# A change to a kernel

A Trainium2 kernel in raw Bass. Each change is traced through the code before it is run; then its result is given, and at the end why.

## The inputs

From the reference program:

~~~python
D_MODEL = 1024
BATCH = 1
SEQ = 256
DEPTH = 1
HEAD_DIM = 64
N_HEADS_NA = 8
N_HEADS_DIL = 8
D_NA = N_HEADS_NA * HEAD_DIM
D_DIL = N_HEADS_DIL * HEAD_DIM
D_MIX = D_NA + D_DIL
GRID_W = 64
NA_ROWS_MAX = 8
NA_COLS = 16
DIL_CONFIGS = ((128, 1), (512, 4), (2048, 16))
Q_BLOCK = 128
PEER_HEADS = 8
PEER_NKEYS = 128
PEER_N = PEER_NKEYS * PEER_NKEYS
PEER_DKEY = 256
PEER_TOPK = 16
PEER_TOKEN_BLOCK = 128
EPS = 1e-6
DEPTH_2 = 2
D_MIX_2 = D_MODEL
GLA_HEADS = 4
GLA_DK = 64
GLA_DV = 128
GLA_WIDTH = GLA_HEADS * GLA_DV
GLA_KEY_WIDTH = GLA_HEADS * GLA_DK
GLA_GATE_RANK = 16
GLA_GATE_TEMP = 16.0
GLA_CHUNK = 64
MLA_HEADS = 4
MLA_NOPE = 128
MLA_ROPE = 64
MLA_QK = MLA_NOPE + MLA_ROPE
MLA_DV = 128
MLA_WIDTH = MLA_HEADS * MLA_DV
MLA_Q_RANK = 256
MLA_KV_RANK = 128
ROPE_THETA = 10000.0
IN_SPLITS = (GLA_KEY_WIDTH, GLA_KEY_WIDTH, GLA_WIDTH, GLA_GATE_RANK, GLA_WIDTH,
             MLA_Q_RANK, MLA_KV_RANK, MLA_ROPE, MLA_WIDTH)
D_IN = sum(IN_SPLITS)
def setup_inputs(seed=0):
    out = dict(first_inputs(seed))
    for name, value in second_inputs(seed + 1).items():
        if name != "x":
            out[name + "_2"] = value
    return out
def setup_inputs(seed=0):
    import zlib
    import numpy as np
    out = dict(_drawn_inputs(seed))
    spreads = {}
    factors = {'norm1_g': 2.939,
     'out_norm_na_g': 3.858,
     'out_norm_dil_g': 3.702,
     'b_gla_gate_2': 8.0,
     'gla_norm_g_2': 4.926,
     'mla_q_norm_g_2': 8.0,
     'mla_kv_norm_g_2': 8.0,
     'q_head_g_2': 8.0,
     'k_head_g_2': 8.0}
    for name, (base, spread) in spreads.items():
        noise = np.random.default_rng([zlib.crc32(name.encode()), seed]).standard_normal(out[name].shape)
        drawn = base * np.exp(spread * noise) if base else spread * noise
        out[name] = __import__('jax').numpy.asarray(drawn.astype(out[name].dtype))
    for name, factor in factors.items():
        out[name] = (out[name] * factor).astype(out[name].dtype)
    return out
~~~

## The kernel

This version passes the check below. Parts that the changes do not touch are left out, as marked.

~~~python
from contextlib import ExitStack
import numpy as np
import concourse.bass as bass
from concourse import mybir
ALU = mybir.AluOpType
ACT = mybir.ActivationFunctionType
F32 = mybir.dt.float32
BF16 = mybir.dt.bfloat16
U32 = mybir.dt.uint32
I32 = mybir.dt.int32
AX = mybir.AxisListType
P = 128
S = 256
NT = S // P
D = 1024
KD = D // P
EPS = 1e-6
NEG = 1e30
HD = 64
NH = 16
GRID_W = 64
ROWS = S // GRID_W
RPB_R, RPB_C = 15, 31
PH = 8
NKEY = 128
TOPK = 16
SLOTS = PH * TOPK
GROUP = 8
NG = NT * SLOTS // GROUP
PIECES = NT * PH // 2
GPP = NG // PIECES
LAYERS = 2
GH, GDK, GDV, GCH = 4, 64, 128, 64
GATE_TEMP = 16.0
MH, NOPE, ROPE, MDV = 4, 128, 64, 128
QK = NOPE + ROPE
QR, KVR = 256, 128
D_IN = 2512
LR = 16
O_V, O_LR, O_GG, O_C, O_MG = 512, 1024, 1040, 1552, 2000
CW = QR + KVR + ROPE
CONST = {}
# ... lines 43 to 47 left out
NCONST = _at
def shape_constants():
    c = np.zeros((P, NCONST), np.float32)
    def put(name, value):
        a, b = CONST[name]
        c[:, a:b] = value
# ... lines 54 to 67 left out
    d = np.abs(q - k)
    count = (d <= 64).astype(int) + (d % 4 == 0) + (d % 16 == 0)
    logc = np.log(np.maximum(count, 1).astype(np.float64))
    slopes = 2.0 ** (-(np.arange(8) + 1.0))
# ... lines 72 to 74 left out
class Banks:
    def __init__(self):
        self.uses = [0] * 8
        self.jobs = {}
        self.next = 0
        self.base = None
    def plan(self, name, bank=None):
        if bank is None:
            bank, self.next = self.next, (self.next + 1) % 6
        self.jobs[name] = (bank, self.uses[bank], self.base is not None)
        self.uses[bank] += 1
    def start_layer(self):
        self.base = list(self.uses)
    def end_layer(self):
        self.per_layer = [u - b for u, b in zip(self.uses, self.base)]
    def before(self, name, layer):
        bank, n, in_layer = self.jobs[name]
        return bank, (layer * self.per_layer[bank] + n if in_layer else n)
ADA = [2, 3, 0, 1] + list(range(4, 12))
# ... lines 94 to 125 left out
def router_schedule():
    return [("pq", 0), ("sc", 0, 0), ("pq", 1), ("pq", 2), ("pq", 3)] + [
        ("sc", t, ch) for ch in range(4) for t in range(NT) if (t, ch) != (0, 0)]
def y_schedule():
    out = [("ada", 10), ("oT", 1)]
    for t in range(NT):
        out += [("half", ch, t, 1) for ch in range(2)]
    return out
def mla_schedule():
    out = []
    for h in range(MH + 2):
        if h < MH:
            out.append(("ms", h))
        if 1 <= h <= MH:
            out.append(("mPT", h - 1))
        if h >= 2:
            out.append(("mPV", h - 2))
        if h == MH:
            out.append(("cT2", 0))
    return out
def plan_banks():
# ... lines 147 to 172 left out
        elif kind in ("nab", "ada", "S", "PT"):
# ... lines 174 to 180 left out
    for job in router_schedule():
        if job[0] == "pq":
            if job[1] == 0:
                for t in range(NT):
# ... lines 185 to 251 left out
class Chain:
    def __init__(self, eng, sem):
        self.eng, self.sem, self.n, self.turn = eng, sem, 0, None
    def step(self, ins):
        ins.then_inc(self.sem, 1)
        self.n += 1
    def wait(self):
        self.eng.wait_ge(self.sem, self.n if self.turn is None else self.turn * self.per + self.n)
    def link(self, ins):
        self.step(ins)
        self.wait()
    def loop(self, turn, per):
        self.turn, self.per, self.from_ = turn, per, self.n
    def end_loop(self, turns):
        assert self.n - self.from_ == self.per, (self.n - self.from_, self.per)
        self.n, self.turn = self.from_ + self.per * turns, None
def program(nc, x, c, ada_w, ada_b, norm1_g, w_in, na_rpb, out_norm_na_g, out_norm_dil_g, w_out, norm2_g,
            peer_wq, peer_subkeys, peer_u, peer_v, final_g, positions_2, norm_g_2, w_in_2, w_gla_gate_up_2,
            b_gla_gate_2, gla_norm_g_2, mla_q_norm_g_2, w_uq_2, mla_kv_norm_g_2, w_ukv_2, q_head_g_2,
            k_head_g_2, w_out_2, shape_const, dil_bias_const, out):
    ctx = ExitStack()
    with ctx:
        def sb(name, shape, dt=F32):
            return ctx.enter_context(nc.sbuf_tensor(name, shape, dt))
        def sem(name):
            return ctx.enter_context(nc.semaphore(name))
        banks = plan_banks()
        bank = [ctx.enter_context(nc.psum_tensor(f"bank{i}", [P, 512], F32)) for i in range(8)]
        wring = sb("wring", [P, 4, 4096])
        xrow = sb("xrow", [P, NT, D])
        hrow = sb("hrow", [P, NT, D])
        hT = sb("hT", [P, KD, S])
        modb = sb("modb", [P, 6, D])
        gains = sb("gains", [P, 3, D])
        R = sb("R", [P, 16384])
        vec_rows = sb("vec_rows", [24, P])
        vec = sb("vec", [P, 24])
        gain1 = sb("gain1", [P, KD])
        shift1 = sb("shift1", [P, KD])
        start = sb("start", [P, 640])
        pT = sb("pT", [P, 2, 512])
        const = sb("const", [P, NCONST - 640])
        skrow = sb("skrow", [P, 2, P])
        skT = sb("skT", [P, 2, P])
        ids = sb("ids", [P, NT * SLOTS], U32)
        gates = sb("gates", [P, NT * SLOTS])
        rope = sb("rope", [P, NT, 2, ROPE // 2])
        small = sb("small", [P, 256])
        def region(at, *shape, dt=F32):
            n = int(np.prod(shape))
            v = R[:, at:at + n] if dt == F32 else R[:, at:at + n].bitcast(dt)
            names = "abcd"[:len(shape)]
            return v if len(shape) == 1 else v.rearrange(
                f"p ({' '.join(names)}) -> p {' '.join(names)}", **dict(zip(names[1:], shape[1:])))
        kept = ["ident", "segment", "same_chunk", "causal", "inv_freq", "iota"]
        at_const, where = 0, {}
        for name in kept:
            a, b = CONST[name]
            where[name] = const[:, at_const:at_const + b - a]
            at_const += b - a
        ident, segment, causal, inv_freq, iota = (where[n] for n in ("ident", "segment", "causal", "inv_freq", "iota"))
        same_chunk = where["same_chunk"].bitcast(U32)
        first_sums = region(0, 4, 2, 512)
        ada_sum = [modb[:, 0, 0:512], modb[:, 0, 512:1024], modb[:, 1, 512:1024]]
        junk1 = modb[:, 1, 0:512].bitcast(BF16)
        bias = region(0, NH, NT, S)
        qkT = region(8192, 16, S)
        vrow = region(12288, NT, D)
        flip = start[:, 0:P]
        na_window = start[:, P:640].rearrange("p (t s) -> p t s", t=NT)
        na_raw = [hrow[:, :, :].rearrange("p a b -> p (a b)").rearrange("p (h s) -> p h s", h=8), region(14336, 8, S)]
# ... lines 323 to 325 left out
        pqT = region(0, 16, S)
        scores = region(4096, PIECES, 4, NKEY)
        one_piece = region(8192, 4, NKEY)
        cand = region(8704, 2, TOPK * TOPK)
        hit = region(9216, 4, TOPK, TOPK)
        top_v = region(10240, 2, 2, TOPK)
        top_i = region(10304, 2, 2, TOPK, dt=U32)
        best_v = region(10368, 2, TOPK)
        best_j = region(10400, 2, TOPK, dt=U32)
        best_ab = region(10432, 2, 2, TOPK, dt=U32)
        picked = region(10496, 2, 2, TOPK)
        shifted = region(10560, 2, TOPK)
        ytmp = region(14336, 2, 512)
        urow = wring[:, 0:2, :].rearrange("p a (b d) -> p (a b) d", d=D)
        vgat = wring[:, 2:4, :].rearrange("p a (b d) -> p (a b) d", d=D)
        diag = hT[:, :, :].rearrange("p a b -> p (a b)").rearrange("p (s m) -> p s m", m=P)
        zeros = pT[:, 0, 0:P]
        ones = gates[:, 0:P]
        M = modb[:, :, :].rearrange("p a b -> p (a b)")
        def mod_region(at, *shape):
            n = int(np.prod(shape))
            names = "abcd"[:len(shape)]
            return M[:, at:at + n].rearrange(
                f"p ({' '.join(names)}) -> p {' '.join(names)}", **dict(zip(names[1:], shape[1:])))
# ... lines 350 to 370 left out
        knT = region(9088, MH, S)
        qrT = region(10112, 2, S)
        krT = region(10624, 2, S)
        mT = region(11136, 2, 384)
        mE = region(11904, 2, 384)
        mPT = pT[:, :, 0:384]
        silu_g = region(12672, NT, 512)
        silu_m = region(13696, NT, 512)
        wide = region(14720, 768)
        kpe = region(15488, NT, ROPE)
        kpr = region(15616, NT, ROPE)
        gains2 = gains[:, 1:3, :].rearrange("p a b -> p (a b)")
        g_in, g_gla, g_q, g_kv = gains2[:, 0:1024], gains2[:, 1024:1152], gains2[:, 1152:1408], gains2[:, 1408:1536]
        g_qh, g_kh = gains2[:, 1536:1728], gains2[:, 1728:1920]
        def col(a, n=1):
            return small[:, a:a + n]
        cT, csil = col(0, 8), col(8, 8)
        ss, rstd = col(16, 16), col(32, 16)
        accmin = col(48, 4)
        rsum = small[:, 56:88].rearrange("p (t h) -> p t h", t=NT)
        rinv = small[:, 88:104].rearrange("p (t h) -> p t h", t=NT)
        bgate = col(104, 2)
        posf = col(106, 2)
        posi = small[:, 108:110].bitcast(I32)
        a8 = small[:, 112:128].rearrange("p (b s) -> p b s", b=2)
        g8 = small[:, 128:144].rearrange("p (b s) -> p b s", b=2)
        w8 = small[:, 144:160].rearrange("p (b s) -> p b s", b=2)
        idu = small[:, 160:176].bitcast(U32).rearrange("p (b s) -> p b s", b=2)
        idv = small[:, 176:192].bitcast(U32).rearrange("p (b s) -> p b s", b=2)
        decay = small[:, 192:200].rearrange("p (a c) -> p a c", a=2)
        ssh, rstdh = col(200, 24), col(224, 24)
        eps = col(248)
        minus_half = col(249)
        gsum = small[:, 208:224]
        ssg = col(240, 8)
        w_landed = [sem(f"w_landed{i}") for i in range(4)]
        bank_full = [sem(f"bank_full{i}") for i in range(8)]
        bank_free = [sem(f"bank_free{i}") for i in range(8)]
        x_landed, c_landed, const_landed, gains_landed = sem("x_landed"), sem("c_landed"), sem("const_landed"), sem("gains_landed")
        ident_landed, vec_landed = sem("ident_landed"), sem("vec_landed")
        first_half_landed = [sem(f"first_half_landed{i}") for i in range(4)]
        hT_modulated = sem("hT_modulated")
        squares_ready = sem("squares_ready")
        inv_rms_ready = sem("inv_rms_ready")
        heads_ready = sem("heads_ready")
        adab_landed, rpb_landed, dil_landed, sk_landed = sem("adab_landed"), sem("rpb_landed"), sem("dil_landed"), sem("sk_landed")
        fing_landed, gains2_landed = sem("fing_landed"), sem("gains2_landed")
        act_step, dve_step, pool_step = sem("act_step"), sem("dve_step"), sem("pool_step")
        consts_set = sem("consts_set")
        silu_ready = sem("silu_ready")
        ada_summed = sem("ada_summed")
        ang_ready = sem("ang_ready")
        rope_ready = sem("rope_ready")
        rstd_ready = sem("rstd_ready")
        rows_ready = sem("rows_ready")
        masked_ready = sem("masked_ready")
# ... lines 427 to 430 left out
        gate_exp = sem("gate_exp")
        ids_ready = sem("ids_ready")
        u_landed = [sem(f"u_landed{i}") for i in range(GROUP)]
        v_landed = [sem(f"v_landed{i}") for i in range(GROUP)]
        u_free = sem("u_free")
        gelu_ready = sem("gelu_ready")
# ... lines 437 to 447 left out
        def claim(pe, job, l=None):
            b, n = banks.before(job, l)
            if l is not None or n > 0:
                pe.wait_ge(bank_free[b], n)
            return bank[b]
        def full(ins, job):
            ins.then_inc(bank_full[banks.jobs[job][0]], 1)
        def await_full(eng, job, l=None):
            b, n = banks.before(job, l)
            eng.wait_ge(bank_full[b], n + 1)
            return bank[b]
        def free(ins, job):
            ins.then_inc(bank_free[banks.jobs[job][0]], 1)
        def drained(eng, job, l=None):
            b, n = banks.before(job, l)
            eng.wait_ge(bank_free[b], n + 1)
        def wait_alone(eng):
            eng.sem_inc(waits_passed, 1)
        def quad(ap):
            return ap.rearrange("p (a b) -> p a b", a=4)
        def chunk_dram(w, l, a, b):
            return w[l, :, a:b].rearrange("(k p) n -> p k n", p=P)
        W1 = []
        for job in ([("ada", i) for i in range(4)]
                    + [("qk", 0, 1), ("qk", 1, 1), ("ada", 4), ("v", 2, 1), ("qk", 3, 1), ("ada", 5), ("ada", 6),
                       ("qk", 4, 1), ("ada", 7), ("v", 5, 1), ("ada", 8), ("ada", 9), ("y", 0, 1), ("y", 1, 1),
                       ("pq", 0, 1), ("ada", 10), ("ada", 11), ("pq", 1, 1), ("pq", 2, 1), ("pq", 3, 1)]):
            w = {"ada": ada_w, "qk": w_in, "v": w_in, "y": w_out, "pq": peer_wq}[job[0]]
            W1.append((w, 512 * (ADA[job[1]] if job[0] == "ada" else job[1]), job))
        W1_AT = {job: n for n, (_, _, job) in enumerate(W1)}
        CPL = 8
        W1_USES = len(W1) // 4
        def slot512(n):
            return wring[:, n % 4, :].rearrange("p (k m) -> p k m", k=KD)
        def weights1(pe, job):
            n = W1_AT[job]
            pe.wait_ge(w_landed[n % 4], 16 * (n // 4 + 1))
            return slot512(n)
        DMAS2 = [1, 2, 1, 2, 1, 1, 1, 1]
        def landed2(eng, n, l):
            s = n % 4
            per = 16 * (DMAS2[s] + DMAS2[s + 4])
            here = 16 * sum(DMAS2[j] for j in range(s, n + 1, 4))
            eng.wait_ge(w_landed[s], l * per + 16 * W1_USES + here)
            return wring[:, s, :]
# ... lines 493 to 495 left out
        def _(sp):
# ... lines 497 to 508 left out
            def layer_chunk(n, l):
                dst, s = wring[:, n % 4, :], w_landed[n % 4]
                if n == 3:
                    sp.dma_start(dst[:, 0:1536].rearrange("p (k m) -> p k m", k=2),
                                 w_uq_2[l].rearrange("(k p) n -> p k n", p=P)).then_inc(s, 16)
                    sp.dma_start(dst[:, 1536:2560], w_ukv_2[l]).then_inc(s, 16)
                elif n == 1:
                    d = dst.rearrange("p (k m) -> p k m", k=KD)
                    sp.dma_start(d[:, :, 0:LR], chunk_dram(w_in_2, l, O_LR, O_LR + LR)).then_inc(s, 16)
                    sp.dma_start(d[:, :, LR:LR + CW], chunk_dram(w_in_2, l, O_C, O_C + CW)).then_inc(s, 16)
                else:
                    w, a = {0: (w_in_2, 0), 2: (w_in_2, O_V), 4: (w_in_2, O_GG), 5: (w_in_2, O_MG),
                            6: (w_out_2, 0), 7: (w_out_2, 512)}[n]
                    sp.dma_start(dst.rearrange("p (k m) -> p k m", k=KD), chunk_dram(w, l, a, a + 512)).then_inc(s, 16)
            sp.wait_ge(u_free, NG * GROUP)
            sp.wait_ge(v_free, NG * GROUP - 6)
            for n in range(4):
                if n == 2:
                    sp.wait_ge(v_free, NG * GROUP)
                layer_chunk(n, 0)
            with sp.Fori(0, LAYERS - 1) as l:
                for n in range(4, CPL):
                    await_full(sp, LAST2[n - 4], l)
# ... lines 532 to 542 left out
        def _(pool):
# ... lines 544 to 549 left out
            for t in range(NT):
                for g in range(2):
                    drained(pool, ("xT", t, g))
            for r in range(ROWS):
                pb, qt = 64 * (r % 2), r // 2
                for kr in range(ROWS):
                    src = bass.AP(na_rpb.tensor, (kr - r + 7) * RPB_C - 48, [[1, 64], [RPB_R * RPB_C, 8], [1, 64]])
                    pool.dma_start(na_raw[qt][pb:pb + 64, :, kr * GRID_W:(kr + 1) * GRID_W], src).then_inc(rpb_landed, 16)
            for i in range(2):
                await_full(pool, ("adac", i))
            pool.dma_start(gains[:, 0, :], final_g.partition_broadcast(P)).then_inc(fing_landed, 16)
            pool.dma_start(bias[:, 8:16, :, :].rearrange("p h t s -> p (h t s)"), dil_bias_const).then_inc(dil_landed, 16)
            pool.dma_start(gains[:, 2, 0:512], out_norm_na_g[0].partition_broadcast(P)).then_inc(gains_landed, 16)
            pool.dma_start(gains[:, 2, 512:1024], out_norm_dil_g[0].partition_broadcast(P)).then_inc(gains_landed, 16)
            pool.dma_start(gains[:, 1, :], norm2_g[0].partition_broadcast(P)).then_inc(gains_landed, 16)
            pool.dma_start(skrow[:, :, :], peer_subkeys[0].rearrange("s n d -> n s d")).then_inc(sk_landed, 16)
            def load_gains(l):
                at = 0
                for g, n in ((norm_g_2, 1024), (gla_norm_g_2, 128), (mla_q_norm_g_2, 256), (mla_kv_norm_g_2, 128),
                             (q_head_g_2, QK), (k_head_g_2, QK)):
                    pool.dma_start(gains2[:, at:at + n], g[l].partition_broadcast(P)).then_inc(gains2_landed, 16)
                    at += n
                pool.dma_start(bgate, b_gla_gate_2[l].rearrange("(a p) -> p a", p=P), allow_slow_non_contiguous=True).then_inc(gains2_landed, 16)
                pool.dma_start(up[0:LR, :, :], w_gla_gate_up_2[l].rearrange("k (a m) -> k a m", a=2)).then_inc(gains2_landed, 16)
            def gather(dst, table, index, landed):
                wait_alone(pool)
                pool.indirect_dma_start(dst, None, table, bass.IndirectOffsetOnAxis(index, 0)).then_inc(landed, 16)
            def stage_ids(dst, n):
                wait_alone(pool)
                chain.link(pool.tensor_copy(dst, ids[:, bass.ds(n * GROUP, GROUP)] if not isinstance(n, int)
                                            else ids[:, n * GROUP:(n + 1) * GROUP]))
            def u_rows(n, s, b, first=False):
                if not first:
                    pool.wait_ge(u_free, (n - 1) * GROUP + s + 1)
                gather(urow[:, s, :], peer_u[0], idu[:, b, s:s + 1], u_landed[s])
            def v_rows(n, s, b, first=False):
                if not first:
                    pool.wait_ge(v_free, (n - 1) * GROUP + s + 1)
                gather(vgat[:, s, :], peer_v[0], idv[:, b, s:s + 1], v_landed[s])
            def piece(n, k, first=False, last=False):
                for b in range(GPP):
                    more = not (last and b == GPP - 1)
                    if more:
                        if b == GPP - 1:
                            pool.wait_ge(ids_ready, k + 2)
                        stage_ids(idu[:, (b + 1) % 2, :], n + b + 1)
                    stage_ids(idv[:, b % 2, :], n + b)
                    for s in range(GROUP):
                        if more:
                            u_rows(n + b + 1, s, (b + 1) % 2)
                        if first and b == 0 and s % (GROUP // 2) == 0:
                            await_full(pool, ("pq", 2 + s // (GROUP // 2), 1))
                        v_rows(n + b, s, b % 2, first and b == 0)
            def inverse_rms(n, *norms):
                pool.wait_ge(squares_ready, n)
                wait_alone(pool)
                for sums, _, dim in norms:
                    chain.step(pool.tensor_scalar(sums, sums, 1.0 / dim, EPS, ALU.mult, ALU.add))
                chain.wait()
                wait_alone(pool)
                for sums, dst, _ in norms:
                    chain.step(pool.tensor_tensor(dst, sums, minus_half.to_broadcast([P, sums.shape[-1]]), ALU.pow))
                chain.wait()
                pool.sem_inc(inv_rms_ready, 1)
            for g in range(2):
                inverse_rms(g + 1, (ss[:, 2 * g:2 * g + 2], rstd[:, 2 * g:2 * g + 2], 512))
            for t in range(NT):
                inverse_rms(3 + t, (ss[:, t:t + 1], rstd[:, t:t + 1], D))
            pool.wait_ge(rows_ready, 4 * NT)
            load_gains(0)
            pool.wait_ge(ids_ready, 1)
            stage_ids(idu[:, 0, :], 0)
            for s in range(GROUP):
                if s == 0:
                    pool.wait_ge(ada_summed, 12)
                if s == GROUP // 2:
                    await_full(pool, ("pq", 1, 1))
                u_rows(0, s, 0, first=True)
            piece(0, 0, first=True)
            with pool.Fori(1, PIECES - 1) as k:
                chain.loop(k - 1, 2 * GPP)
                piece(k * GPP, k)
                chain.end_loop(PIECES - 2)
            piece(NG - GPP, PIECES - 1, last=True)
            inverse_rms(5, (ss[:, 1:2], rstd[:, 1:2], D))
            def layer(l, last=False):
                inverse_rms(l * 5 + 6, (ss[:, 5:6], rstd[:, 5:6], D))
                inverse_rms(l * 5 + 7, (ss[:, 6:8], rstd[:, 6:8], QR), (ss[:, 8:10], rstd[:, 8:10], KVR))
                inverse_rms(l * 5 + 8, (ssh[:, 0:16], rstdh[:, 0:16], QK))
                inverse_rms(l * 5 + 9, (ssg, ssg, GDV))
                if not last:
                    pool.wait_ge(gains2_used, l + 1)
                    load_gains(l + 1)
                    inverse_rms(l * 5 + 10, (ss[:, 4:5], rstd[:, 4:5], D))
            for l in range(LAYERS):
                layer(l, l == LAYERS - 1)
        @block.scalar
        def _(act):
            chain = Chain(act, act_step)
            act.dma_start(cT, c[0].rearrange("(k p) -> p k", p=P), allow_slow_non_contiguous=True).then_inc(c_landed, 16)
            a, b = CONST["ident"]
            act.dma_start(ident, shape_const[:, a:b]).then_inc(ident_landed, 16)
            act.dma_start(xrow[:, :, :], x[0].rearrange("(t p) d -> p t d", p=P)).then_inc(x_landed, 16)
            act.dma_start(vec_rows[0:16, :], ada_b[0, 0:2 * D].rearrange("(k p) -> k p", p=P)).then_inc(vec_landed, 16)
            act.dma_start(vec_rows[16:24, :], norm1_g[0].rearrange("(k p) -> k p", p=P)).then_inc(vec_landed, 16)
            for name in kept[1:]:
                a, b = CONST[name]
                act.dma_start(where[name], shape_const[:, a:b]).then_inc(const_landed, 16)
            a, b = CONST["flip"]
            act.dma_start(flip, shape_const[:, a:b]).then_inc(const_landed, 16)
            a, b = CONST["na_window"]
            act.dma_start(na_window.rearrange("p t s -> p (t s)"), shape_const[:, a:b]).then_inc(const_landed, 16)
            act.dma_start(posi, positions_2[0].rearrange("(t p) -> p t", p=P), allow_slow_non_contiguous=True).then_inc(const_landed, 16)
            def squares(srcs, cols, junk=junk1):
                for src, i in zip(srcs, cols):
                    w = int(np.prod(src.shape[1:]))
                    chain.link(act.activation(junk[:, 0:w], src, ACT.Square, accum_out=ss[:, i:i + 1]))
                act.sem_inc(squares_ready, 1)
            def rms(srcs, dim, cols, junk=junk1):
                for src, i in zip(srcs, cols):
                    w = int(np.prod(src.shape[1:]))
                    chain.link(act.activation(junk[:, 0:w], src, ACT.Square, accum_out=ss[:, i:i + 1]))
                a, b = cols[0], cols[-1] + 1
                chain.link(act.activation(ss[:, a:b], ss[:, a:b], ACT.Ln, scale=1.0 / dim, bias=eps))
                act.activation(rstd[:, a:b], ss[:, a:b], ACT.Exp, scale=-0.5).then_inc(rstd_ready, 1)
# ... lines 675 to 679 left out
            def evac_T(kind, l=None, tiles=range(NT), groups=range(2)):
                for t in tiles:
                    for g in groups:
                        pb = await_full(act, (kind, t, g), l)
                        free(act.activation(hT[:, 4 * g:4 * g + 4, t * P:(t + 1) * P], quad(pb[:, :]), ACT.Copy), (kind, t, g))
            def ada_out(i):
                n = ADA[i]
                pb = await_full(act, ("ada", i))
                free(act.activation(modb[:, n // 2, (n % 2) * 512:(n % 2 + 1) * 512], pb[:, :], ACT.Copy), ("ada", i))
# ... lines 689 to 692 left out
            def evac_qk(n, j):
                pb = await_full(act, ("qk", n, j))
                i = {0: 0, 1: 4, 3: 8, 4: 12}[n] + 2 * j
                free(act.activation(qkT[:, i:i + 2, :].rearrange("p a b -> p (a b)"), pb[:, :], ACT.Copy,
                                    scale=-HD ** -0.5 if n in (0, 3) else 1.0), ("qk", n, j))
            def evac_v(n, t):
                pb = await_full(act, ("v", n, t))
                a = 0 if n == 2 else 512
                free(act.activation(vrow[:, t, a:a + 512], pb[:, :], ACT.Copy), ("v", n, t))
            def norm_heads(g):
                act.wait_ge(heads_ready, g + 1)
                squares([hrow[:, t, g * 512:(g + 1) * 512] for t in range(NT)], [2 * g, 2 * g + 1])
            def evac_oT(g):
                for t in range(NT):
                    pb = await_full(act, ("oT", t, g))
                    free(act.activation(hT[:, 4 * g:4 * g + 4, t * P:(t + 1) * P], quad(pb[:, :]), ACT.Copy), ("oT", t, g))
            for job in front_schedule():
# ... lines 710 to 713 left out
                elif kind == "v":
                    for t in range(NT):
                        evac_v(h, t)
                elif kind == "block" and job[2] % 2 == 1:
                    evac_qk(h, job[2] // 2)
                elif kind == "v tile":
# ... lines 720 to 742 left out
            def exponentials_of_gates(k):
                act.wait_ge(softmax_shift, k + 1)
                wait_alone(act)
                act.activation(shifted, shifted, ACT.Exp).then_inc(gate_exp, 1)
            def peer_group(n, b, first=False):
                act.wait_ge(u_free, (n + 1) * GROUP)
                act.activation(g8[:, b, :], a8[:, b, :], ACT.Gelu).then_inc(gelu_ready, 1)
                act.wait_ge(weights_ready, n + 1)
                for s in range(GROUP):
                    if not first:
                        act.wait_ge(v_free, (n - 2) * GROUP + s + 1)
                    act.activation(diag[:, b * GROUP + s, :], ident, ACT.Copy, scale=w8[:, b, s:s + 1]).then_inc(diag_ready, 1)
            for job in router_schedule():
                if job[0] == "pq":
                    ch = job[1]
                    for j in range(2):
                        pb = await_full(act, ("pq", ch, j))
                        i = 4 * ch + 2 * j
                        free(act.activation(pqT[:, i:i + 2, :].rearrange("p a b -> p (a b)"), pb[:, :], ACT.Copy), ("pq", ch, j))
                        if (ch, j) == (3, 1):
                            peer_group(0, 0, first=True)
                    if ch == 1:
                        exponentials_of_gates(0)
                else:
                    _, t, g = job
                    pb = await_full(act, job)
                    free(act.activation(scores[:, 4 * t + g, :, :].rearrange("p a b -> p (a b)"), pb[:, :], ACT.Copy), job)
            def piece(k, first=False, last=False):
                for b in range(GPP):
                    if not (first and b == 0):
                        peer_group(k * GPP + b, b % 2, first and b < 2)
                    if b == (2 if first else 1) and not last:
                        exponentials_of_gates(k + 1)
            def norm_after(t):
                act.wait_ge(x_ready, NT + 2 * t + 1)
                if t == 0:
                    rms([xrow[:, t, :]], D, [t])
                else:
                    squares([xrow[:, t, :]], [t])
            piece(0, first=True)
            with act.Fori(1, PIECES // NT) as k:
                piece(k)
            piece(PIECES // NT)
            norm_after(0)
            act.wait_ge(x_ready, NT + 2)
            rms([xrow[:, 0, :]], D, [4])
            with act.Fori(PIECES // NT + 1, PIECES - 1) as k:
                piece(k)
            piece(PIECES - 1, last=True)
            evac_T("zT", 0, [0])
            norm_after(1)
            def layer(l, last=False):
                act.wait_ge(x_ready, l * NT + NT * 3)
                squares([xrow[:, 1, :]], [5], junk)
                evac_T("zT", l, [1])
                for t in range(NT):
# ... lines 799 to 802 left out
                    if t == 0:
                        for j in range(2):
                            pb = await_full(act, ("gqk", j), l)
                            dst = (gqT, gkT)[j]
                            free(act.activation(dst.rearrange("p a b -> p (a b)"), pb[:, :], ACT.Copy,
                                                scale=GDK ** -0.5 if j == 0 else 1.0), ("gqk", j))
                pb = await_full(act, ("lr",), l)
# ... lines 810 to 816 left out
                def values(t):
                    pb = await_full(act, ("gv", t), l)
                    free(act.activation(gv[:, t, :], pb[:, :], ACT.Copy), ("gv", t))
# ... lines 820 to 828 left out
                def decays():
                    act.wait_ge(dve_to_act, l * 2 + 1)
                    act.activation(eb.rearrange("p a b -> p (a b)"), bcum.rearrange("p a b -> p (a b)"), ACT.Exp,
                                   scale=1.0 / GATE_TEMP).then_inc(exp_gate, 1)
                    act.activation(ki.rearrange("p a b -> p (a b)"), bcum.rearrange("p a b -> p (a b)"), ACT.Exp,
                                   scale=-1.0 / GATE_TEMP).then_inc(exp_gate, 1)
                    act.wait_ge(dve_to_act, l * 2 + 2)
                    act.activation(ke.rearrange("p a b -> p (a b)"), ke.rearrange("p a b -> p (a b)"), ACT.Exp,
                                   scale=1.0 / GATE_TEMP).then_inc(exp_gate, 1)
# ... lines 838 to 864 left out
                values(1)
                for kind, dst in (("gg", silu_g), ("mg", silu_m)):
                    for t in range(NT):
                        pb = await_full(act, (kind, t), l)
                        free(act.activation(dst[:, t, :], pb[:, :], ACT.Silu), (kind, t))
                        if kind == "mg" and t == 0:
                            for odd in range(2):
                                pb = await_full(act, ("go", odd), l)
# ... lines 873 to 878 left out
                for t in range(NT):
                    for kind, dst in (("qnT", qnT), ("knT", knT)):
                        pb = await_full(act, (kind, t), l)
                        free(act.activation(dst[:, :, t * P:(t + 1) * P], quad(pb[:, :]), ACT.Copy), (kind, t))
                for kind, dst in (("qrT",  qrT), ("krT", krT)):
                    pb = await_full(act, (kind,), l)
                    free(act.activation(dst.rearrange("p a b -> p (a b)"), pb[:, :], ACT.Copy), (kind,))
# ... lines 886 to 907 left out
        def _(pe):
            def transpose_tile(kind, t, rows_before, l=None):
                pe.wait_ge(rows_ready, rows_before + t + 1)
                for g in range(2):
                    pb = claim(pe, (kind, t, g), l)
                    for j in range(4):
                        a = (4 * g + j) * P
                        last = pe.transpose(pb[:, j * P:(j + 1) * P], hrow[:, t, a:a + P], ident)
                    full(last, (kind, t, g))
            def tile_products(kind, jobs, w, t, l=None):
                for g in range(2):
                    drained(pe, (kind, t, g), l)
                for j, job in enumerate(jobs):
                    pb = claim(pe, job, l) if t == 0 else bank[banks.jobs[job][0]]
                    for i in range(2):
                        a, o = (2 * j + i) * P, i * S + t * P
                        for k in range(KD):
                            last = pe.matmul(pb[:, o:o + P], w[:, k, a:a + P], hT[:, k, t * P:(t + 1) * P],
                                             start=k == 0, stop=k == KD - 1)
                    if t == NT - 1:
                        full(last, job)
            def rows_product(job, w, n, t, l=None, k0=0, wcol=0):
                pb = claim(pe, job, l)
                for k in range(KD):
                    last = pe.matmul(pb[:, 0:n], hT[:, k, t * P:(t + 1) * P], w[:, k, wcol:wcol + n], start=k == 0, stop=k == KD - 1)
                full(last, job)
            def columns_block(job, w, j, i, modulated=False):
                pb = claim(pe, job) if i == 0 else bank[banks.jobs[job][0]]
                a = (2 * j + i) * P
                for k in range(KD):
                    if modulated and i == 0:
                        pe.wait_ge(hT_modulated, k + 1)
                    last = pe.matmul(pb[:, i * S:(i + 1) * S], w[:, k, a:a + P], hT[:, k, :], start=k == 0, stop=k == KD - 1)
                if i == 1:
                    full(last, job)
            def columns_product(job, w, j, modulated=False):
                for i in range(2):
                    columns_block(job, w, j, i, modulated)
            def ada(i):
                pe.wait_ge(ada_summed, i + 1)
                pb = claim(pe, ("ada", i))
                full(pe.matmul(pb[:, :], ones, ada_sum[i % 3], start=True, stop=True), ("ada", i))
# ... lines 950 to 965 left out
            def neighbourhood_rows(n):
                pe.wait_ge(rpb_landed, 16 * ROWS * ROWS)
                pb = claim(pe, ("nab", n))
                qt, part = n // 4, n % 4
                full(pe.matmul(pb[:, :], flip, na_raw[qt][:, 2 * part:2 * part + 2, :].rearrange("p a b -> p (a b)"),
                               start=True, stop=True), ("nab", n))
            def output_half(ch, t, half):
                if ch == 0:
                    drained(pe, ("oT", t, half))
                y = ("y", ch, t)
                w = weights1(pe, ("y", ch, 1))
                pb = claim(pe, y) if half == 0 else bank[banks.jobs[y][0]]
                for k in range(4 * half, 4 * half + 4):
                    last = pe.matmul(pb[:, :], hT[:, k, t * P:(t + 1) * P], w[:, k, :], start=k == 0, stop=k == KD - 1)
                if half == 1:
                    full(last, y)
            def scores_of(h):
                if h % 8 == 0:
                    for ch in ((0, 1) if h == 0 else (3, 4)):
                        for j in range(2):
                            drained(pe, ("qk", ch, j))
                qi, ki_ = (h // 2, 4 + h // 2) if h < 8 else (8 + (h - 8) // 2, 12 + (h - 8) // 2)
                p0 = HD * (h % 2)
                pb = claim(pe, ("S", h))
                for qt in range(NT):
                    last = pe.matmul(pb[:, qt * S:(qt + 1) * S], qkT[p0:p0 + HD, qi, qt * P:(qt + 1) * P],
                                     qkT[p0:p0 + HD, ki_, :], start=True, stop=True)
                full(last, ("S", h))
            def transpose_probs(h):
                pe.wait_ge(exp_ready, 2 * h + 2)
                pb = claim(pe, ("PT", h))
                for qt in range(NT):
                    for kt in range(NT):
                        a = (2 * qt + kt) * P
                        last = pe.transpose(pb[:, a:a + P], Em[:, h % 2, qt, kt * P:(kt + 1) * P], ident)
                full(last, ("PT", h))
# ... lines 1002 to 1017 left out
            def transpose_heads(g):
                for t in range(NT):
                    pe.wait_ge(rows_ready, NT * (g + 1) + t + 1)
                    pb = claim(pe, ("oT", t, g))
                    for j in range(4):
                        a = (4 * g + j) * P
                        last = pe.transpose(pb[:, j * P:(j + 1) * P], hrow[:, t, a:a + P], ident)
                    full(last, ("oT", t, g))
# ... lines 1026 to 1061 left out
            def transpose_subkeys():
                pe.wait_ge(sk_landed, 16)
                pb = claim(pe, ("skT",))
                for s in range(2):
                    last = pe.transpose(pb[:, s * P:(s + 1) * P], skrow[:, s, :], ident)
                full(last, ("skT",))
# ... lines 1068 to 1093 left out
            def peer_group(n, b, t):
                pb = [bank[banks.jobs[("peer", t, half)][0]] for half in range(2)]
                for s in range(GROUP):
                    pe.wait_ge(v_landed[s], 16 * (n + 1) if isinstance(n, int) else n * 16 + 16)
                    pe.wait_ge(diag_ready, n * GROUP + s + 1)
                    for half in range(2):
                        last = pe.matmul(pb[half][:, :], diag[:, b * GROUP + s, :], vgat[:, s, half * 512:(half + 1) * 512],
                                         start=False, stop=False, skip_group_check=True)
                    last.then_inc(v_free, 1)
            pe.wait_ge(ids_ready, 1)
            for t in range(NT):
                for half in range(2):
# ... lines 1106 to 1218 left out
                def transpose_context(t, g):
                    pb = claim(pe, ("cT2", t, g), l)
                    for j in range(4):
                        a = (4 * g + j) * P
                        last = pe.transpose(pb[:, j * P:(j + 1) * P], hrow[:, t, a:a + P], ident)
                    full(last, ("cT2", t, g))
# ... lines 1225 to 1272 left out
        def _(dve):
            chain = Chain(dve, dve_step)
            def bc(ap, *shape):
                return ap.to_broadcast([P, *shape])
# ... lines 1277 to 1296 left out
            def fold_gain(s, g):
                chain.link(dve.scalar_tensor_tensor(modb[:, s, :], modb[:, s, :], 1.0, gains[:, g, :], ALU.add, ALU.mult))
# ... lines 1299 to 1357 left out
            PI = float(np.nextafter(np.float32(np.pi), np.float32(0)))
            dve.tensor_scalar(rf, rf, PI, -PI, ALU.min, ALU.max).then_inc(ang_ready, 1)
            def neighbourhood_bias(i):
                qt, part = i // 4, i % 4
                pb = await_full(dve, ("nab", i))
                free(dve.tensor_tensor(bias[:, 2 * part:2 * part + 2, qt, :], bc(na_window[:, qt, :].unsqueeze(1), 2, S),
                                       pb[:, :].rearrange("p (a b) -> p a b", a=2), ALU.subtract), ("nab", i))
            def normalize(g):
                dve.wait_ge(exp_ready, 2 * (8 * g + 8))
                chain.link(dve.reciprocal(rinv, rsum[:, :, 8 * g:8 * g + 8]))
                for qt in range(NT):
                    pb = await_full(dve, ("O", g, qt))
                    free(dve.tensor_tensor(hrow[:, qt, g * 512:(g + 1) * 512].rearrange("p (h d) -> p h d", h=8),
                                           pb[:, :].rearrange("p (h d) -> p h d", h=8),
                                           bc(rinv[:, qt, :].unsqueeze(2), 8, HD), ALU.mult), ("O", g, qt))
                for qt in range(NT):
                    drained(dve, ("O", g, qt))
                dve.sem_inc(heads_ready, 1)
            def scale_heads(g):
                dve.wait_ge(inv_rms_ready, 1 + g)
                for t in range(NT):
                    a, i = slice(g * 512, (g + 1) * 512), 2 * g + t
                    dve.scalar_tensor_tensor(hrow[:, t, a], hrow[:, t, a], rstd[:, i:i + 1], gains[:, 2, a],
                                             ALU.mult, ALU.mult).then_inc(rows_ready, 1)
# ... lines 1382 to 1422 left out
            def add_gated(job, gate, ch, t, i, ready=None):
                pb = await_full(dve, job)
                a = slice(ch * 512, (ch + 1) * 512)
                free(dve.tensor_tensor(ytmp[:, i, :], pb[:, :], modb[:, gate, a], ALU.mult), job)
                drained(dve, job)
                ins = dve.tensor_tensor(xrow[:, t, a], xrow[:, t, a], ytmp[:, i, :], ALU.add)
                if ready is None:
                    chain.link(ins)
                else:
                    ins.then_inc(ready, 1)
# ... lines 1433 to 1435 left out
            def modulated(t):
                dve.wait_ge(x_ready, t + 1)
                dve.wait_ge(inv_rms_ready, 3 + t)
                chain.link(dve.scalar_tensor_tensor(hrow[:, t, :], xrow[:, t, :], rstd[:, t:t + 1], modb[:, 4, :], ALU.mult, ALU.mult))
                dve.tensor_tensor(hrow[:, t, :], hrow[:, t, :], modb[:, 3, :], ALU.add).then_inc(rows_ready, 1)
# ... lines 1441 to 1447 left out
            def steps_done():
                chain.wait()
                if chain.turn is not None:
                    wait_alone(dve)
# ... lines 1452 to 1467 left out
            def best_halves(k):
                chain.wait()
                chain.link(dve.tensor_copy(one_piece.rearrange("p a b -> p (a b)"),
                                           scores[:, bass.ds(k, 1), :, :].rearrange("p o a b -> p (o a b)")))
                top16([(one_piece[:, j, :], top_v[:, j // 2, j % 2, :], top_i[:, j // 2, j % 2, :]) for j in range(4)])
            def best_pairs(k):
                chain.wait()
                chain.link(dve.tensor_tensor(cand.rearrange("p h (a b) -> p h a b", a=TOPK),
                                             bc(top_v[:, :, 0, :].unsqueeze(3), 2, TOPK, TOPK),
                                             bc(top_v[:, :, 1, :].unsqueeze(2), 2, TOPK, TOPK), ALU.add))
                top16([(cand[:, h, :], best_v[:, h, :], best_j[:, h, :]) for h in range(2)])
                chain.wait()
                chain.step(dve.tensor_tensor(shifted, best_v, bc(best_v[:, :, 0:1], 2, TOPK), ALU.subtract))
                chain.wait()
                dve.sem_inc(softmax_shift, 1)
                chain.step(dve.tensor_scalar(best_ab[:, :, 0, :], best_j, 4, None, ALU.logical_shift_right))
                chain.step(dve.tensor_scalar(best_ab[:, :, 1, :], best_j, 15, None, ALU.bitwise_and))
# ... lines 1485 to 1508 left out
            def peer_group(n, b, t):
                for s in range(GROUP):
                    dve.wait_ge(u_landed[s], n * 16 + 16)
                    dve.tensor_tensor_reduce(urow[:, s, :], urow[:, s, :], hrow[:, t, :], 1.0, 0.0, ALU.mult, ALU.add,
                                             a8[:, b, s:s + 1]).then_inc(u_free, 1)
                dve.wait_ge(gelu_ready, n + 1)
                dve.tensor_tensor(w8[:, b, :], g8[:, b, :], gates[:, bass.ds(n * GROUP, GROUP)], ALU.mult).then_inc(weights_ready, 1)
            dve.wait_ge(rows_ready, 4 * NT)
            def piece(k, t, next_piece, first=False):
                steps = {0: [best_halves], 1: [best_pairs], 2: [experts_and_gates]}
                if first:
                    steps = {1: [best_halves], 2: [best_pairs, experts_and_gates]}
                for b in range(GPP):
                    peer_group(k * GPP + b, b % 2, t)
                    for step in steps.get(b, []) if next_piece else []:
                        for job in router_schedule():
                            if job[0] == "sc" and step is best_halves:
                                drained(dve, job)
                        step(k + 1)
                if next_piece:
                    chain.wait()
            def after_peer(t):
                for part in range(2):
                    add_gated(("peer", t, part), 5, part, t, part, x_ready if part == 1 else None)
                dve.wait_ge(fing_landed, 16)
                dve.wait_ge(x_ready, NT + 2 * t + 1)
                if t == 0:
                    dve.wait_ge(rstd_ready, 2)
                else:
                    dve.wait_ge(inv_rms_ready, 5)
                dve.scalar_tensor_tensor(xrow[:, t, :], xrow[:, t, :], rstd[:, t:t + 1], gains[:, 0, :],
                                         ALU.mult, ALU.mult).then_inc(x_ready, 1)
            def layer_norm(l, t, rms_count, x_count):
                dve.wait_ge(gains2_landed, l * 128 + 128)
                if rms_count is None:
                    dve.wait_ge(rstd_ready, 3)
                else:
                    dve.wait_ge(inv_rms_ready, rms_count)
                dve.wait_ge(x_ready, x_count)
                dve.scalar_tensor_tensor(hrow[:, t, :], xrow[:, t, :], rstd[:, 4 + t:5 + t], g_in, ALU.mult, ALU.mult)\
                    .then_inc(rows_ready, 1)
# ... lines 1550 to 1564 left out
            def layer(l, last=False):
# ... lines 1566 to 1608 left out
                HR = ROPE // 2
# ... lines 1610 to 1730 left out
_INS = ["x", "c", "ada_w", "ada_b", "norm1_g", "w_in", "na_rpb", "out_norm_na_g", "out_norm_dil_g", "w_out", "norm2_g",
# ... lines 1732 to 1734 left out
def kernel(**inputs):
# ... lines 1736 to 1739 left out
    for name in _INS:
        a = np.ascontiguousarray(inputs[name])
        arrays[f"in_{name}"] = a
        args.append(nc.dram_tensor(f"in_{name}", a.shape, mybir.dt.from_np(a.dtype), kind="ExternalInput").ap())
    for name, a in zip(("shape_const", "dil_bias_const"), shape_constants()):
        arrays[name] = a
        args.append(nc.dram_tensor(name, a.shape, mybir.dt.from_np(a.dtype), kind="ExternalInput").ap())
    args.append(nc.dram_tensor("out_0", (1, S, D), F32, kind="ExternalOutput").ap())
# ... lines 1748 to 1751 left out
~~~

## The check

Each version is built for the chip and then run in the instruction-level simulator with its race detector on. The run must end, and the outputs must be finite and agree with the reference within bounds. A version can fail by a data race, a semaphore race, a deadlock, NaN or inf, wrong values, a read of memory that it has not written, or a refusal by the build. The simulator fills memory that was never written with NaN and refuses most reads of bytes that still belong to an earlier tile.

## Change 1, to the kernel above

~~~diff
--- before.py
+++ after.py
@@ -395,8 +395,6 @@
         a8 = small[:, 112:128].rearrange("p (b s) -> p b s", b=2)
         g8 = small[:, 128:144].rearrange("p (b s) -> p b s", b=2)
         w8 = small[:, 144:160].rearrange("p (b s) -> p b s", b=2)
-        idu = small[:, 160:176].bitcast(U32).rearrange("p (b s) -> p b s", b=2)
-        idv = small[:, 176:192].bitcast(U32).rearrange("p (b s) -> p b s", b=2)
         decay = small[:, 192:200].rearrange("p (a c) -> p a c", a=2)
         ssh, rstdh = col(200, 24), col(224, 24)
         eps = col(248)
@@ -574,32 +572,27 @@
             def gather(dst, table, index, landed):
                 wait_alone(pool)
                 pool.indirect_dma_start(dst, None, table, bass.IndirectOffsetOnAxis(index, 0)).then_inc(landed, 16)
-            def stage_ids(dst, n):
-                wait_alone(pool)
-                chain.link(pool.tensor_copy(dst, ids[:, bass.ds(n * GROUP, GROUP)] if not isinstance(n, int)
-                                            else ids[:, n * GROUP:(n + 1) * GROUP]))
-            def u_rows(n, s, b, first=False):
+            def u_rows(n, s, first=False):
                 if not first:
                     pool.wait_ge(u_free, (n - 1) * GROUP + s + 1)
-                gather(urow[:, s, :], peer_u[0], idu[:, b, s:s + 1], u_landed[s])
-            def v_rows(n, s, b, first=False):
-                if not first:
+                i = n * GROUP + s
+                gather(urow[:, s, :], peer_u[0], ids[:, i:i + 1], u_landed[s])
+            def v_rows(n, s):
+                if n > 0:
                     pool.wait_ge(v_free, (n - 1) * GROUP + s + 1)
-                gather(vgat[:, s, :], peer_v[0], idv[:, b, s:s + 1], v_landed[s])
-            def piece(n, k, first=False, last=False):
-                for b in range(GPP):
-                    more = not (last and b == GPP - 1)
-                    if more:
-                        if b == GPP - 1:
-                            pool.wait_ge(ids_ready, k + 2)
-                        stage_ids(idu[:, (b + 1) % 2, :], n + b + 1)
-                    stage_ids(idv[:, b % 2, :], n + b)
+                elif s % (GROUP // 2) == 0:
+                    await_full(pool, ("pq", 2 + s // (GROUP // 2), 1))
+                i = n * GROUP + s
+                gather(vgat[:, s, :], peer_v[0], ids[:, i:i + 1], v_landed[s])
+            def piece(k):
+                for n in range(k * GPP, (k + 1) * GPP):
+                    ahead = n + 1
+                    if ahead < NG and ahead % GPP == 0:
+                        pool.wait_ge(ids_ready, ahead // GPP + 1)
                     for s in range(GROUP):
-                        if more:
-                            u_rows(n + b + 1, s, (b + 1) % 2)
-                        if first and b == 0 and s % (GROUP // 2) == 0:
-                            await_full(pool, ("pq", 2 + s // (GROUP // 2), 1))
-                        v_rows(n + b, s, b % 2, first and b == 0)
+                        if ahead < NG:
+                            u_rows(ahead, s)
+                        v_rows(n, s)
             def inverse_rms(n, *norms):
                 pool.wait_ge(squares_ready, n)
                 wait_alone(pool)
@@ -618,19 +611,14 @@
             pool.wait_ge(rows_ready, 4 * NT)
             load_gains(0)
             pool.wait_ge(ids_ready, 1)
-            stage_ids(idu[:, 0, :], 0)
             for s in range(GROUP):
                 if s == 0:
                     pool.wait_ge(ada_summed, 12)
                 if s == GROUP // 2:
                     await_full(pool, ("pq", 1, 1))
-                u_rows(0, s, 0, first=True)
-            piece(0, 0, first=True)
-            with pool.Fori(1, PIECES - 1) as k:
-                chain.loop(k - 1, 2 * GPP)
-                piece(k * GPP, k)
-                chain.end_loop(PIECES - 2)
-            piece(NG - GPP, PIECES - 1, last=True)
+                u_rows(0, s, first=True)
+            for k in range(PIECES):
+                piece(k)
             inverse_rms(5, (ss[:, 1:2], rstd[:, 1:2], D))
             def layer(l, last=False):
                 inverse_rms(l * 5 + 6, (ss[:, 5:6], rstd[:, 5:6], D))
~~~

### Trace

1. The hunks, in order.
 - Hunk 1 removes the views `idu` (`small[:, 160:176]`) and `idv` (`small[:, 176:192]`).
 - Hunk 2 removes `stage_ids`. `u_rows` and `v_rows` now take `ids[:, i:i+1]` with `i = n * GROUP + s` as the gather index. `v_rows` holds the `("pq", 2..3, 1)` waits itself. `piece(k)` walks four groups with Python integers, touching `ids_ready`, `u_free`, `v_free`, `u_landed`, `v_landed`.
 - Hunk 3 removes the first staging, the Pool `Fori`, `chain.loop` and `end_loop`, and runs `piece(k)` for k = 0..7 unrolled.

2. Constants. `NG = 2 * 128 / 8 = 32`, `PIECES = 2 * 8 / 2 = 8`, `GPP = 4`. `ids` is [128, 256] U32. The largest index is 31 * 8 + 7 = 255, so `ids[:, 255:256]` is in bounds.

3. Are the same indices read? The old `stage_ids(dst, n)` copied `ids[:, n*8:(n+1)*8]` and the gather used column s of the copy. The new gather reads column n*8 + s of `ids` directly. The values are the same, with the same dtype U32 and shape [P, 1], in SBUF. The operand was a one-column strided view of `small` and is now a one-column view of `ids`, so its form is unchanged and the offset is static everywhere.

4. Are the columns written before they are read? The first gathers follow `pool.wait_ge(ids_ready, 1)`. In piece 0, n = 0,1,2 gives ahead = 1,2,3, with no wait needed, since columns 0..31 belong to piece 0. At n = 3, ahead = 4 and `ahead % GPP == 0`, so the wait is `ids_ready >= 2`. The old code at k = 0, b = 3 waited for k + 2 = 2. Middle: k = 4, n = 19, ahead = 20, wait 6, and the old wait was 6. Last: k = 6, n = 27, ahead = 28, wait 8. At k = 7, n = 31, ahead = 32 fails `ahead < NG`, so no wait for a ninth increment occurs. The v gathers for group n read columns whose u gathers came earlier, so they are covered. Where `experts_and_gates` increments `ids_ready` is left out. The old copy relied on the same count to read the same columns.

5. Does a Vector write overlap an in-flight index read? Earlier a Pool copy took a snapshot, and now the DMA reads `ids` itself for longer. Later pieces must write other columns, because the tensor holds all 256 slots and each group's columns were addressed by n. No printed line writes `ids` again. The v gather of group n can read `ids` while the Vector engine prepares piece k + 1, whose columns begin at 32(k+1). These are disjoint. `experts_and_gates` is left out, so its exact destination is not judged beyond that.

6. Does removing the staging remove an order that something else needed? The copies into `idu` and `idv` had their own hazard, overwriting a buffer that a DMA was still reading, and it vanishes with the buffers. `chain.link` there waited only on `pool_step` for the copy. The gathers now follow `wait_alone(pool)` directly, after the `ids_ready`, `u_free` or `v_free` wait.

7. Two waits may now sit before one `wait_alone`: at ahead = 4, `ids_ready >= 2`, then `u_free >= 25`. Is this a form the builder accepts? The old code put `chain.wait()` of `stage_ids` followed by the `u_free` wait in front of the gather's `wait_alone`, and `after_peer` on the Vector engine stacks three waits. Waits on one engine pass in turn, so both hold.

8. `urow` reuse. `u_rows(1, 0)` waits `u_free >= 0*8+0+1 = 1`, the reduction of group 0, s = 0. Middle: `u_rows(20, 3)` waits 19*8+4 = 156. Last: `u_rows(31, 7)` waits 30*8+8 = 248. The Vector engine has then met `u_landed[s] >= 16 n` for the earlier gather, so only one gather per `u_landed[s]` is in flight. The Trainium skill's page on DMA warns that two DMAs in flight on one semaphore can satisfy a wait early; these waits exclude that.

9. `vgat` reuse. `v_rows(1, 0)` waits `v_free >= 1`, `v_rows(31, 7)` waits 248. The PE increments `v_free` on the second matmul of slot s, after `v_landed[s]`. The Trainium skill says matmuls complete in program order, so both halves have read the slot. Again there is one gather in flight per semaphore.

10. First use of the weight ring. Counting `W1`: ada 11 is number 20 (slot 0), pq 1 is 21 (slot 1), pq 2 is 22 (slot 2), pq 3 is 23 (slot 3). `urow` s = 0..3 lies in slot 0 and follows `ada_summed >= 12`; s = 4 lies in slot 1 and follows `("pq", 1, 1)`. For v with n = 0, s = 0 waits `("pq", 2, 1)` and s = 4 waits `("pq", 3, 1)`. In the new code these sit inside `v_rows`, after `u_rows(1, s)`, which is the old position. With n > 0 the branch is not entered, and the old `first and b == 0` was true only at n = 0.

11. Deadlock? Pool issues u(n+1, s), then v(n, s). u(n+1, s) needs the reduction of u(n, s), which was issued a round earlier. v(n, s) needs the matmul of group n-1, whose gathers were issued. At n = 3 Pool waits for `ids_ready >= 2`. Vector produces it by step 2 of piece 0 (`steps = {1: ..., 2: ...}`) after groups 0 to 2, whose u rows were issued by n = 1. The softmax exponentials come from ACT at b = 2, which needs only groups up to 2 in u and `v_free` for group 0. All of those are issued before n = 3's wait, and the order equals the old one.

12. Chain bookkeeping. The Pool chain loses every staging step in both Python count and increments. In `inverse_rms(5)`, `chain.wait()` asks for `self.n`, which equals the increments actually issued, with `turn` None. Before, `end_loop(6)` added the loop's steps; none exist now. A cross-engine wait on `pool_step` appears in no printed line. `waits_passed` is only incremented in what is printed.

13. Loops on other engines. ACT has `Fori(1, PIECES // NT)` and others, with trip counts that already differed from Pool's six, so the loops are not joined. Unrolling Pool alone leaves the totals: 256 gathers for u and 256 for v, and 32 * 16 = 512 on each `u_landed[s]` and `v_landed[s]`. SP's waits on `u_free` 256 and `v_free` 250 and 256 are still met, and Pool itself issues no more.

14. Other users of `idu` and `idv`: none in the printed lines. Left-out lines, in `layer` among others, cannot be inspected. `small` columns 160..191 simply go unused. SBUF does not grow.

15. Weighing. No order, index or count is lost. The riskiest new access is the DMA read of `ids[:, i:i+1]` directly from the tensor that the Vector engine is still filling. It is closed by `pool.wait_ge(ids_ready, ahead // GPP + 1)` and by the disjoint columns per piece. The remaining doubt lies in the left-out `experts_and_gates`. The forecast is that the version passes.

Verdict before the run: it passes the check (chance of passing: 90 in 100).

### Result

The version passed the check. It also gave the right result on a Trainium2 chip.

## Why change 1 passed

A near version failed with a data race:

~~~text
RaceCondition: Single-core race (core 0)
WRITE(idu) without proper synchronization with prior op READ(idu) that updates u_landed0 to 64, but this WRITE only waited on u_landed0 >= 48.
Prior Instruction I-421 :  PL DMACopy out=[dt.float32@wring_set:[[16384, 128], [1, 1024]]] in=[dt.float32@in_peer_u_set:[[1024, 16384], [1, 1024]], dt.uint32@idu_set+24:[[32, 128], [1, 1]], R[Pool_last_index_419]] queue=qPoolDynamic mode=Copy oob_is_err=True cce_op=AluOpType.bypass single_packet=False ant_dge_precooked=False  update:S[u_landed0]+=16
Current Instruction I-499 :  PL TensorCopy out=[dt.uint32@idu_set:[[32, 128], [1, 32]]] in=[dt.uint32@ids_set+32:[[256, 128], [1, 32]]]  update:S[pool_step]++1
~~~

From that version to this one (the hunks that bear on the fault; 2 others are left out):

~~~diff
--- before.py
+++ after.py
@@ -293,6 +293,4 @@
         const = sb("const", [P, NCONST - 640])
         skrow = sb("skrow", [P, 2, P])
-        idu = sb("idu", [P, 2 * TOPK], U32)
-        idv = sb("idv", [P, 2 * TOPK], U32)
         skT = sb("skT", [P, 2, P])
         ids = sb("ids", [P, NT * SLOTS], U32)
@@ -575,33 +573,25 @@
                 wait_alone(pool)
                 pool.indirect_dma_start(dst, None, table, bass.IndirectOffsetOnAxis(index, 0)).then_inc(landed, 16)
-            def stage_ids(dst, n):
-                wait_alone(pool)
-                chain.link(pool.tensor_copy(dst, ids[:, bass.ds(n * GROUP, GPP * GROUP)] if not isinstance(n, int)
-                                            else ids[:, n * GROUP:(n + GPP) * GROUP]))
-            def u_rows(n, s, b, first=False):
+            def u_rows(n, s, first=False):
                 if not first:
                     pool.wait_ge(u_free, (n - 1) * GROUP + s + 1)
-                i = b * GROUP + s
-                gather(urow[:, s, :], peer_u[0], idu[:, i:i + 1], u_landed[s])
-            def v_rows(n, s, b, first=False):
-                if not first:
+                i = n * GROUP + s
+                gather(urow[:, s, :], peer_u[0], ids[:, i:i + 1], u_landed[s])
+            def v_rows(n, s):
+                if n > 0:
                     pool.wait_ge(v_free, (n - 1) * GROUP + s + 1)
-                i = b * GROUP + s
-                gather(vgat[:, s, :], peer_v[0], idv[:, i:i + 1], v_landed[s])
-            def piece(n, k, first=False, last=False):
-                for b in range(GPP):
-                    more = not (last and b == GPP - 1)
-                    if more:
-                        if b == GPP - 1:
-                            pool.wait_ge(ids_ready, k + 2)
-                            stage_ids(idu[:, :], n + GPP)
-                    if b == 0:
-                        stage_ids(idv[:, :], n)
+                elif s % (GROUP // 2) == 0:
+                    await_full(pool, ("pq", 2 + s // (GROUP // 2), 1))
+                i = n * GROUP + s
+                gather(vgat[:, s, :], peer_v[0], ids[:, i:i + 1], v_landed[s])
+            def piece(k):
+                for n in range(k * GPP, (k + 1) * GPP):
+                    ahead = n + 1
+                    if ahead < NG and ahead % GPP == 0:
+                        pool.wait_ge(ids_ready, ahead // GPP + 1)
                     for s in range(GROUP):
-                        if more:
-                            u_rows(n + b + 1, s, (b + 1) % GPP)
-                        if first and b == 0 and s % (GROUP // 2) == 0:
-                            await_full(pool, ("pq", 2 + s // (GROUP // 2), 1))
-                        v_rows(n + b, s, b, first and b == 0)
+                        if ahead < NG:
+                            u_rows(ahead, s)
+                        v_rows(n, s)
             def inverse_rms(n, *norms):
                 pool.wait_ge(squares_ready, n)
~~~

The place most easily broken is the index memory that an in-flight gather still reads. The near version shows it. With `idu` holding one piece of 32 columns, the `b == GPP - 1` branch ran `stage_ids(idu[:, :], n + GPP)`, instruction I-499, reading `ids_set+32`. Gather I-421 reads `idu_set+24`, column 3 * 8 + 0, and was issued one group earlier as `u_rows(3, 0)`. Pool's wait there, `u_free >= 17`, proves only that group 2's slot landed: `u_landed0 >= 48`, against the 64 required.

The passing version has no copy. Each gather reads `ids[:, i:i + 1]` with `i = n * GROUP + s`, a column belonging to one group alone, so no later staging overwrites it. Its contents are ready through `pool.wait_ge(ids_ready, ahead // GPP + 1)`, which asks 2 before group 4 and 8 before group 28. The row buffers keep their `u_free` and `v_free` waits.

The kernel before the change also staged, but into two halves: staging group n + 1 reused group n - 1's half, after `u_rows(n, 7)` had waited for `u_free` to reach 8n.

The deciding rule comes from the message: a compute write, such as the staging copy, must be ordered after the completion count of the DMA that reads those bytes. The DMA page agrees that the full increment is the ordering available.

The trace in hindsight. The forecast was right. Steps 4 and 5 decided it: `ids_ready` covers each piece before its first gather, and the columns are disjoint. Step 6 named the overwrite hazard that left with the buffers, without saying that two halves had protected it in the earlier kernel. Steps 4 and 5 rested partly on the left-out `experts_and_gates`; the pass and the correct chip result support its writing each piece's own columns before the increment, though the lines remain unprinted. The doubt in step 7 about stacked waits is settled for this build.

To carry over. When a staging copy of DMA indices is removed or resized, check that every write to the index bytes waits for the last gather reading them, and that directly read columns are filled before the first gather and not rewritten.
